# A change to a kernel

A Trainium2 kernel in Tile. Each change is traced through the code before it is run; then its result is given, and at the end why.

## The inputs

From the reference program:

~~~python
D_MODEL = 1024
BATCH = 1
SEQ = 256
DEPTH = 2
HEAD_DIM = 64
D_MIX = D_MODEL
D_CONV = D_MIX // 4
D_SSM = D_MIX // 4
D_SB = D_MIX // 4
D_NSA = D_MIX - D_CONV - D_SSM - D_SB
CONV_WIDTH = 3
SSM_GROUP = 16
SSM_N_GROUPS = D_SSM // SSM_GROUP
SSM_STATE = 64
SSM_DT_MIN = 1e-3
SSM_DT_MAX = 1e-1
SSM_MAX_RE = -1e-4
SB_HEADS = D_SB // HEAD_DIM
NSA_HEADS = D_NSA // HEAD_DIM
NSA_KV_HEADS = 2
NSA_HPG = NSA_HEADS // NSA_KV_HEADS
CMP_LEN = 32
CMP_STRIDE = 16
CMP_HIDDEN = 4 * HEAD_DIM
SLC_BLOCK = 64
SLC_TOPK = 16
WINDOW = 512
FORCE_BONUS = 1e4
NEG_INF = -1e30
Q_BLOCK = 128
ROPE_THETA = 10000.0
RMS_EPS = 1e-6
D_FF = 7 * D_MODEL // 2
N_EXPERTS = 8
TOP_K = 2
N_DENSE = (DEPTH + 1) // 2
N_MOE = DEPTH // 2
N_CONV_COLS = 3 * D_CONV
N_SSM_COLS = D_SSM
N_SB_COLS = 3 * D_SB
N_NSA_KV_COLS = 6 * NSA_KV_HEADS * HEAD_DIM
N_NSA_COLS = D_NSA + N_NSA_KV_COLS + 3 * NSA_HEADS
N_IN = N_CONV_COLS + N_SSM_COLS + N_SB_COLS + N_NSA_COLS
~~~

The reference program's inputs, by name, type and shape:

~~~text
x: float32 [1, 256, 1024]
c: float32 [1, 1024]
positions: int32 [1, 256]
ada_w: float32 [2, 1024, 6144]
ada_b: float32 [2, 6144]
norm_mix_g: float32 [2, 1024]
norm_ffn_g: float32 [2, 1024]
w_in: float32 [2, 1024, 2828]
w_out: float32 [2, 1024, 1024]
conv_w: float32 [2, 3, 256]
ssm_lam_re: float32 [2, 16, 64]
ssm_lam_im: float32 [2, 16, 64]
ssm_b_re: float32 [2, 16, 64, 16]
ssm_b_im: float32 [2, 16, 64, 16]
ssm_c_re: float32 [2, 16, 16, 64]
ssm_c_im: float32 [2, 16, 16, 64]
ssm_d: float32 [2, 256]
ssm_log_dt: float32 [2, 16]
ssm_w_glu: float32 [2, 256, 256]
nsa_q_norm_g: float32 [2, 64]
nsa_k_norm_g: float32 [2, 64]
cmp_pos_k: float32 [2, 32, 64]
cmp_pos_v: float32 [2, 32, 64]
cmp_k_w1: float32 [2, 2048, 256]
cmp_k_w2: float32 [2, 256, 64]
cmp_v_w1: float32 [2, 2048, 256]
cmp_v_w2: float32 [2, 256, 64]
ffn_w_gate: float32 [1, 1024, 3584]
ffn_w_up: float32 [1, 1024, 3584]
ffn_w_down: float32 [1, 3584, 1024]
moe_router: float32 [1, 1024, 8]
moe_w_gate: float32 [1, 8, 1024, 3584]
moe_w_up: float32 [1, 8, 1024, 3584]
moe_w_down: float32 [1, 8, 3584, 1024]
~~~

## The kernel

This version passes the check below. Parts that the changes do not touch are left out, as marked.

~~~python
import math
from contextlib import ExitStack
import numpy as np
import concourse.bass as bass
import concourse.tile as tile
from concourse import mybir
from concourse._compat import with_exitstack
F32 = mybir.dt.float32
F32R = mybir.dt.float32r
I32 = mybir.dt.int32
AF = mybir.ActivationFunctionType
OP = mybir.AluOpType
AX = mybir.AxisListType
PSUM = bass.MemoryType.PSUM
T, D, E = 256, 1024, 8
KD = D // 128
NT = T // 128
CAP = 96
PI = math.pi
MAGIC = 12582912.0
C1 = 6.28125
C2 = 2.0 * math.pi - 6.28125
INV_FREQ = [
# ... lines 24 to 31 left out
def _fields(spec):
    off, out = 0, {}
    for n, w in spec:
        out[n] = (off, w)
        off += w
    return out, off
SP, NSP = _fields([("gmix", 8), ("gffn", 8), ("bcol", 48), ("conv", 6), ("d8", 8), ("posk", 16), ("posv", 16),
                   ("qg", 64), ("kg", 64), ("gatew", 96), ("bre", 128), ("bim", 128), ("cre", 128), ("cim", 128),
                   ("kw2", 128), ("vw2", 128), ("wglu", 512), ("router", 256)])
CS, NCS = _fields([("ident", 128), ("tri", 128), ("negtri", 128), ("caus", 128), ("cmpadd", 32), ("cmpmul", 32),
                   ("iota", 128), ("invf", 32), ("tie", 64), ("j", 64), ("sel4", 4), ("hm", 4), ("sel8", 8)])
def consts():
    c = np.zeros((128, NCS), np.float32)
    p = np.arange(128)[:, None]
    f = np.arange(128)[None, :]
    def put(n, v):
        o, w = CS[n]
        c[:, o:o + w] = v
    put("ident", p == f)
    put("tri", p < f)
    put("negtri", -(p >= f).astype(np.float32))
    put("caus", np.where(f <= p, 0.0, -1e30))
    t = np.concatenate([p, p + 128], 1)[:, :, None]
    n = np.arange(16)[None, None, :]
    ok = (16 * n + 31 <= t) & (n < 15)
    put("cmpadd", np.where(ok, 0.0, -1e30).reshape(128, 32))
    put("cmpmul", ok.reshape(128, 32))
    put("iota", np.broadcast_to(f, (128, 128)))
    put("invf", np.asarray(INV_FREQ, np.float32)[None, :])
    e = np.arange(8)
    put("tie", (e[None, :] < e[:, None]).astype(np.float32).reshape(1, 64))
    put("j", np.arange(64)[None, :])
    put("sel8", p % 32 == np.arange(8)[None, :])
    put("hm", p // 16 == np.arange(4)[None, :])
    put("sel4", p == 32 * np.arange(4)[None, :])
    return c
def lay_out(I):
    g = {k: np.ascontiguousarray(v) for k, v in I.items()}
    o = {}
    o["x"] = np.ascontiguousarray(g["x"].reshape(T, KD, 128).transpose(2, 1, 0))
    o["cc"] = np.ascontiguousarray(g["c"].reshape(KD, 128).T)
    pos = g["positions"].reshape(T)
    n = np.minimum(16 * np.arange(16) + 31, T - 1)
    o["pos"] = np.ascontiguousarray(np.stack([pos[:128], pos[128:], pos[np.tile(n, 8)]], 1))
# ... lines 76 to 78 left out
    gt = np.concatenate([2816 + h * 3 + np.arange(3) for h in hp])
    perm = np.concatenate([np.arange(768, 1024), kv[0], kv[1], nq, kv[2], kv[4], np.arange(1536, 1792), kv[3], kv[5],
                           np.arange(1024, 1536), np.arange(256, 768), np.arange(0, 256)])
    o["w_in"] = blocks(g["w_in"][:, :, perm])
    o["s5p"] = np.ascontiguousarray(np.stack([
        np.stack([state_cols(g["ssm_lam_re"][l]), state_cols(g["ssm_lam_im"][l]),
                  state_cols(np.broadcast_to(g["ssm_log_dt"][l][:, None], (16, 64)))], 1)
        for l in range(2)], 1))
    sp = []
    for l in range(2):
        f = {}
        f["gmix"] = g["norm_mix_g"][l].reshape(KD, 128).T
        f["gffn"] = g["norm_ffn_g"][l].reshape(KD, 128).T
        f["bcol"] = g["ada_b"][l].reshape(48, 128).T
        f["conv"] = g["conv_w"][l].reshape(3, 2, 128).transpose(2, 1, 0).reshape(128, 6)
        f["d8"] = np.tile(g["ssm_d"][l].reshape(8, 32).T, (4, 1))
        f["posk"] = g["cmp_pos_k"][l].reshape(16, 128).T
        f["posv"] = g["cmp_pos_v"][l].reshape(16, 128).T
        f["qg"] = np.broadcast_to(g["nsa_q_norm_g"][l], (128, 64))
        f["kg"] = np.broadcast_to(g["nsa_k_norm_g"][l], (128, 64))
        f["gatew"] = g["w_in"][l][:, gt].reshape(KD, 128, 12).transpose(1, 0, 2).reshape(128, 96)
        for a, b in (("bre", "ssm_b_re"), ("bim", "ssm_b_im")):
            f[a] = g[b][l].reshape(8, 128, 16).transpose(1, 0, 2).reshape(128, 128)
        for a, b in (("cre", "ssm_c_re"), ("cim", "ssm_c_im")):
            f[a] = g[b][l].transpose(0, 2, 1).reshape(8, 128, 16).transpose(1, 0, 2).reshape(128, 128)
        f["kw2"] = g["cmp_k_w2"][l].reshape(2, 128, 64).transpose(1, 0, 2).reshape(128, 128)
        f["vw2"] = g["cmp_v_w2"][l].reshape(2, 128, 64).transpose(1, 0, 2).reshape(128, 128)
        f["wglu"] = g["ssm_w_glu"][l].reshape(2, 128, 256).transpose(1, 0, 2).reshape(128, 512)
        rw = np.zeros((128, KD, 32), np.float32)
        rw[:, :, :E] = g["moe_router"][0].reshape(KD, 128, E).transpose(1, 0, 2)
        f["router"] = rw.reshape(128, 256)
        sp.append(np.concatenate([np.asarray(f[n], np.float32) for n in SP], 1))
    o["sp"] = np.ascontiguousarray(np.stack(sp))
    ada = g["ada_w"].reshape(2, 4, 2, 128, 6, D).transpose(0, 4, 1, 3, 2, 5)
    o["ada_w"] = ada.reshape(2, 6, 4, 128, 2 * D)
    for hf in range(2):
        h = ada[0, :2, ..., hf * 512:hf * 512 + 512]
        o["ada_w"][0, hf] = h.transpose(1, 2, 3, 0, 4).reshape(4, 128, 2 * D)
    for n in ("w_out", "ffn_w_down", "moe_w_down"):
        o[n] = rows(g[n].reshape(-1, D), 2, D)
    for n in ("cmp_k_w1", "cmp_v_w1"):
        o[n] = rows(g[n].reshape(-1, 256), 8, 256)
    for n in ("moe_w_gate", "moe_w_up"):
        o[n] = np.ascontiguousarray(g[n][0].reshape(E, 2, 4, 128, 7, 512).transpose(0, 4, 1, 3, 2, 5))
    o["ffn_w_gate"], o["ffn_w_up"] = blocks(g["ffn_w_gate"]), blocks(g["ffn_w_up"])
    o["cst"] = consts()
    return o
def blocks(w):
    n = w.shape[0]
    return np.ascontiguousarray(w.reshape(n, KD, 128, -1, 256).transpose(0, 3, 2, 1, 4))
def rows(w, k, n):
    return np.ascontiguousarray(w.reshape(-1, k, 128, n).transpose(0, 2, 1, 3))
def state_cols(a):
    return np.ascontiguousarray(a).reshape(8, 128).T
RAW, WH, WL, NS2 = 9, 4, 3, 11
NB, NA, PREP, AT = 4, 2, 2, 12
@with_exitstack
def trunk(ctx: ExitStack, tc: tile.TileContext, I, out):
    nc = tc.nc
    V, S, G, PE = nc.vector, nc.scalar, nc.gpsimd, nc.tensor
    sb = ctx.enter_context(tc.tile_pool(name="sb", bufs=1))
    ps = ctx.enter_context(tc.tile_pool(name="ps", bufs=1, space=PSUM))
    cnt = [0]
    NPS = {"ps": 2, "acc": 6}
    def nm(n):
        cnt[0] += 1
        return f"{n}_{cnt[0]}"
    def st(shape, tag, bufs=1, dt=F32):
        return sb.tile(shape, dt, tag=tag, bufs=bufs, name=nm(tag))
    def s2(shape, dt=F32):
        return st(shape, "s2", NS2, dt)
    def bank(tag="acc"):
        return ps.tile([128, 512], F32, tag=tag, bufs=NPS[tag], name=nm(tag))
    def ts(o, a, s1, s2=None, op0=OP.mult, op1=None, eng=None):
        if s2 is None:
            (eng or V).tensor_scalar(o, a, s1, None, op0=op0)
        else:
            (eng or V).tensor_scalar(o, a, s1, s2, op0=op0, op1=op1)
    def tt(o, a, b, op=OP.mult):
        return V.tensor_tensor(o, a, b, op=op)
    def stt(o, a, s, b, op0=OP.mult, op1=OP.add):
        return V.scalar_tensor_tensor(o, a, s, b, op0=op0, op1=op1)
    def act(o, a, f, **k):
        S.activation(o, a, f, **k)
    cc = st([128, KD], "cc")
    nc.sync.dma_start(cc, I["cc"])
# ... lines 165 to 174 left out
    def C(n):
        o, w = CS[n]
        return cst[:, o:o + w]
    ident = C("ident")
    sps = {}
    NSA = SP["bcol"][0] + SP["bcol"][1]
    def load_sp(l):
        sps[l] = st([128, 2048], "sp")[:, :NSP - NSA]
        nc.sync.dma_start(sps[l], I["sp"][l, :, NSA:])
    def P(l, n, lo=0, hi=None):
        o, w = SP[n]
        s_, o = (spa[:, l], o) if o < NSA else (sps[l], o - NSA)
        return s_[:, o + lo:o + (w if hi is None else hi)]
    ones = st([128, 1], "ones")
    V.memset(ones, 1.0)
# ... lines 190 to 195 left out
    mix = st([128, 2048], "mix")
    KEPT, _ = _fields([("KT", 1024), ("s5_bb", 256), ("kcn", 128), ("sc", 128), ("rc", 96), ("rs", 96), ("hk", 64), ("s5_LP", 160), ("s5_cf", 32)])
    def kept(n, *shape):
        o, w = KEPT[n]
        names = " ".join("abcd"[:len(shape)])
        return mix[:, o:o + w].rearrange(f"p ({names}) -> p {names}", **dict(zip("abcd", shape)))
    spare = []
    def raw():
        if not spare:
            return st([128, 2048], "raw", RAW)
        spare.append(spare.pop(0))
        return st([128, 2048], spare[-1], RAW if spare[-1] == "raw" else 1)
    def load(src, a, b):
        r = raw()
        v = r[:, :a * b].rearrange("p (a b) -> p a b", a=a)
        nc.sync.dma_start(v, src)
        return v
    def split(v):
        shp = list(v.shape)
        n = shp[1] * shp[2]
        hi = st([128, 1024], "wh", WH, F32R)
        lo = st([128, 1024], "wl", WL, F32R)
        h = hi[:, :n].rearrange("p (a b) -> p a b", a=shp[1])
        w = lo[:, :n].rearrange("p (a b) -> p a b", a=shp[1])
        act(h, v, AF.Copy)
        tt(w, v, h.bitcast(F32), OP.subtract)
        return h, w
    def stream(src):
        a, b = src.shape[1], src.shape[2]
        v = load(src, a, b)
        step = max(1, 1024 // b)
        for k0 in range(0, a, step):
            h, w = split(v[:, k0:k0 + step])
            for k in range(step):
                yield k0 + k, h[:, k], w[:, k]
    def mm3(o, lh, ll, rh, rl, start, stop):
        PE.matmul(o, lh, rh, start=start, stop=False, skip_group_check=True)
        PE.matmul(o, lh, rl, start=False, stop=False, skip_group_check=True)
        return PE.matmul(o, ll, rh, start=False, stop=stop, skip_group_check=True)
    cond = st([128, KD], "cond")
    act(cond, cc, AF.Silu)
    mod = {}
    def run(*gens):
        for g in gens:
            for _ in g:
                pass
    def drive(main, sides):
        for _ in main:
            for g in list(sides):
                if next(g, 0) == 0:
                    sides.remove(g)
        while sides:
            for g in list(sides):
                if next(g, 0) == 0:
                    sides.remove(g)
    def ada_col(l, j, tag):
        accs = s2([128, 512]), s2([128, 512])
        for h in range(4):
            v = ada_load(l, j, h)
            for k in range(2):
                c = h * 2 + k
                for q in range(2):
                    w = v[:, k, q * 512:(q + 1) * 512]
                    if c:
                        stt(accs[q], w, cond[:, c:c + 1], accs[q])
                    else:
                        ts(accs[q], w, cond[:, :1])
            yield
        p = bank()
        for q in range(4):
            PE.matmul(p[32 * q:32 * q + 32, :256], ones.to_broadcast([128, 32]), accs[q // 2][:, (q % 2) * 256:(q % 2 + 1) * 256],
                      start=True, stop=True, skip_group_check=True)
        turn_row(l, j, tag, p)
        yield
    early = {}
    def ada_load(l, j, h):
        return load(I["ada_w"][l, j, h].rearrange("p (k f) -> p k f", k=2), 2, D)
    def turn_row(l, j, tag, p):
        r = s2([128, 2, 128])
        act(r.rearrange("p a b -> p (a b)"), p[:, :256], AF.Copy)
        for h in range(2):
            PE.matmul(p[:, 256 + h * 4:260 + h * 4], r[:, h], C("sel4"), start=True, stop=True, skip_group_check=True)
        m = mod[l, j] = st([128, KD], tag, 2 if tag == "c_gf" else 1)
        tt(m.rearrange("p (q h) -> p h q", h=2), p[:, 256:264].rearrange("p (h q) -> p h q", h=2),
           P(l, "bcol", j * 8, j * 8 + 8).rearrange("p (q h) -> p h q", h=2), OP.add)
    def ada_pe(l, j, tag):
        p = bank("ps" if (l, j) in early else "acc")
        for h in range(4):
            v = early[l, j][h] if (l, j) in early else ada_load(l, j, h)
            for k in range(2):
                for q in range(4):
                    PE.matmul(p[32 * q:32 * q + 32, :256], cond[:, h * 2 + k:h * 2 + k + 1].to_broadcast([128, 32]), v[:, k, q * 256:(q + 1) * 256],
                              start=(h == 0 and k == 0), stop=(h == 3 and k == 1), skip_group_check=True)
            yield
        turn_row(l, j, tag, p)
        yield
    def ada_half(l, hf):
        if not hf:
            mod[l, 0], mod[l, 1] = st([128, KD], "c_sh"), st([128, KD], "c_sc")
        p = bank()
        for h in range(4):
            v = load(I["ada_w"][l, hf, h].rearrange("p (k f) -> p k f", k=2), 2, D).rearrange("p k (j f) -> p k j f", j=2)
            for k in range(2):
                for q in range(4):
                    PE.matmul(p[32 * q:32 * q + 32, :256], cond[:, h * 2 + k:h * 2 + k + 1].to_broadcast([128, 32]),
                              v[:, k, q // 2, (q % 2) * 256:(q % 2 + 1) * 256],
                              start=(h == 0 and k == 0), stop=(h == 3 and k == 1), skip_group_check=True)
        r = s2([128, 2, 128])
        act(r.rearrange("p a b -> p (a b)"), p[:, :256], AF.Copy)
        for h in range(2):
            PE.matmul(p[:, 256 + h * 4:260 + h * 4], r[:, h], C("sel4"), start=True, stop=True, skip_group_check=True)
        for j in range(2):
            c = hf * 4
# ... lines 309 to 311 left out
    def row_of(col):
        r = []
        for h in range(2):
            dg = s2([128, 512])
            tt(dg.rearrange("p (c n) -> p c n", c=4), ident[:, None, :].to_broadcast([128, 4, 128]),
               col[:, h * 4:h * 4 + 4, None].to_broadcast([128, 4, 128]))
            p = bank()
            PE.matmul(p, ones.to_broadcast([128, 128]), dg, start=True, stop=True)
            q = s2([128, 512])
            act(q, p, AF.Copy)
            r.append(q)
        return r
    def reduce2pi(r, a, n):
        ts(n, a, 1.0 / (2 * PI), MAGIC, OP.mult, OP.add)
        ts(n, n, MAGIC, None, OP.subtract)
        stt(r, n, -C1, a)
        stt(r, n, -C2, r)
        ts(r, r, PI, -PI, OP.min, OP.max)
    def sincos(s, c, r, n):
        stt(n, r, -1.0, r, OP.mult, OP.max)
        act(s, r, AF.Sin)
        act(c, n, AF.Sin, scale=-1.0, bias=hpi[:, :1])
    s5w = {}
    def s5_prep(l):
# ... lines 336 to 340 left out
        RT = s2([128, 8, 64])
# ... lines 342 to 347 left out
        cr, ci = cf[:, l, 0, :, None].to_broadcast(v16), cf[:, l, 1, :, None].to_broadcast(v16)
        for q, (a, b) in enumerate(((br, cr), (bi, ci), (bi, cr), (br, ci))):
            tt(tmp[q][:, 0], a, b)
        tt(bb[:, 0], tmp[0][:, 0], tmp[1][:, 0], OP.subtract)
# ... lines 352 to 385 left out
        BT = st([128, 2, 8, 128], "xt", 2)
# ... lines 387 to 398 left out
        KT = kept("KT", 8, 128)
# ... lines 400 to 411 left out
    def rstd(src_ss, n, width, scale):
        ms = st([128, n], "ms", 2)
        pn = src_ss.shape[0]
        m = ms[:pn, :width]
        ts(m, src_ss, scale, 1e-6, OP.mult, OP.add)
        G.tensor_tensor(m, m, mhalf[:pn, :width], op=OP.pow)
        return ms
    def scales(between=None):
        p = bank()
        for k2 in range(KD // 2):
# ... lines 422 to 430 left out
        pt = tokens(p, "sel8", 1)
# ... lines 432 to 438 left out
    def tokens(p, sel, n):
        w = st([128, T], "k1", 3)
        act(w, p[:, :T], AF.Copy)
        pt = bank()
        for t in range(NT):
            newest[:] = [PE.matmul(pt[:, t * n:t * n + n], w[:, t * 128:(t + 1) * 128], C(sel)[:, :n], start=True, stop=True)]
        return pt
    def gain(l, which, scale, lo=0, hi=KD):
        gs = st([128, KD], "gs", 2)
        ts(gs[:, lo:hi], scale[:, lo:hi], 1.0, None, OP.add)
        tt(gs[:, lo:hi], gs[:, lo:hi], P(l, which, lo, hi))
        return gs
    def gained(gs, lo=0, hi=KD):
        u = {}
        for k2 in range(lo // 2, hi // 2):
            u[k2] = s2([128, 2, T])
            for kk in range(2):
                k = 2 * k2 + kk
                ts(u[k2][:, kk], x[:, k], gs[:, k:k + 1])
        return u
    def norm(l, which, shift, scale, old=None, lo=0, hi=KD):
        gs = gain(l, which, scale, lo, hi)
        rB, ah, al = old or (scales()[0], st([128, KD, T], "ah", 1, F32R), st([128, KD, T], "al", 1, F32R))
        u = gained(gs, lo, hi)
        for k2 in range(lo // 2, hi // 2):
            tt(u[k2], u[k2], rB[:, None, :].to_broadcast([128, 2, T]))
            for kk in range(2):
                k = 2 * k2 + kk
                act(ah[:, k], u[k2][:, kk], AF.Identity, bias=shift[:, k:k + 1])
                last = stt(al[:, k], u[k2][:, kk], shift[:, k:k + 1], ah[:, k].bitcast(F32), OP.add, OP.subtract)
        return rB, ah, al, last.ins
    def hop(n, l):
        for _ in range(1 + PAUSE.get((n, l), 0)):
            yield
    PAUSE = {('stick0', 0): 1, ('s52', 1): 3, ('compress4', 1): 6, ('rope_norm0', 1): 2, ('s51', 1): 4, ('stick3', 1): 4, ('compress3', 1): 3, ('sparse5', 0): 2, ('compress0', 0): 1, ('s58', 0): 4, ('compress4', 0): 3, ('conv_v0', 0): 1, ('extra0', 0): 2, ('s51', 0): 1, ('rope_norm1', 0): 4, ('rope0', 0): 4, ('gates0', 0): 7, ('s57', 0): 1, ('sparse1', 0): 1}
    ORDER = (6, 7, 4, 5, 8, 9, 10)
    def mixer(l, ah, al, extra=(), second=None, ahead=None):
# ... lines 476 to 478 left out
        def put_y(k, full):
            act(yh[:, k], full, AF.Copy)
            tt(yl[:, k], full, yh[:, k].bitcast(F32), OP.subtract)
        def prod(c, token, lo=0, hi=KD, tag="ps"):
            if not lo:
                bk[c] = bank(tag)
# ... lines 485 to 495 left out
        bk = {}
        R = {}
# ... lines 498 to 516 left out
        def s5():
            cT, sT, RT, Cs, BT, KT = s5w[l]
            U = s2([128, 8, 64])
# ... lines 520 to 529 left out
            W = [bank(), bank()]
# ... lines 531 to 534 left out
            W = [w.rearrange("p (i j) -> p i j", i=8) for w in W]
# ... lines 536 to 547 left out
            H = [s2([128, 8, 64]) for _ in range(2)]
# ... lines 549 to 606 left out
        def compress():
# ... lines 608 to 657 left out
            yield
        def rope_norm(dst, src, tabs, g, tmp):
            pn, n = src.shape[0], src.shape[1]
            xg, m1, m2 = tmp
# ... lines 662 to 691 left out
        def evac(c, name, scale, eng):
            R[name] = s2([128, 2, T])
            if eng == "act":
                act(fl(R[name]), bk[c], AF.Copy, scale=scale)
            else:
                V.tensor_copy(fl(R[name]), bk[c])
            yield
        def diag(a):
            d = a.rearrange("p (b n) -> p b n", b=3)[:, ::2]
            G.affine_select(d, d, pattern=[[0, 2], [1, 128]], base=0, channel_multiplier=-1, compare_op=OP.is_gt, fill=0.0)
# ... lines 702 to 736 left out
        def sticks():
            po = bank()
            gens = [stick(h, po) for h in range(4)]
            live = []
            while gens or live:
                if gens and len(live) < 2:
                    live.append(gens.pop(0))
                for g in list(live):
                    if next(g, 0) == 0:
                        live.remove(g)
                yield
# ... lines 748 to 796 left out
        def head(o, pov, pcT):
# ... lines 798 to 827 left out
            for j in range(2):
# ... lines 829 to 836 left out
                else:
                    V.tensor_copy(pTs, pT[:, :384])
                probs.append(pTs)
                yield
            PE.matmul(od, vc[:, o], pcT, start=True, stop=False, skip_group_check=True)
            for j in range(2):
                v = slice(j * 128 + g * 64, j * 128 + g * 64 + 64)
                pTs = probs[2 + j]
                PE.matmul(od, nv[:, 0, v], pTs[:, :256], start=False, stop=False, skip_group_check=True)
                PE.matmul(od[:, 128:], nv[:, 1, v], pTs[:, 256:384], start=False, stop=(j == 1), skip_group_check=True)
            yield
        def conv_v():
            R["cv"] = []
            for c in range(2):
                cv = st([128, T + 2], "cv", 2)
                V.memset(cv[:, 0:2], 0.0)
                tt(cv[:, 2:], bk[9][:, c * T:(c + 1) * T], R["gc"][:, c])
                R["cv"].append(cv)
            yield from hop("conv_v0", l)
            yv = R["yv"] = s2([128, 2, T])
            for c in range(2):
                w = lambda i: P(l, "conv", c * 3 + i, c * 3 + i + 1)
                cv = R["cv"][c]
                ts(yv[:, c], cv[:, 2:], w(2))
# ... lines 861 to 863 left out
        def conv_y():
            yv = R["yv"]
            tt(fl(yv), bk[10], fl(yv))
            for c in range(2):
                put_y(c, yv[:, c])
            yield
        sides = []
        def main():
            lo = [0] * 4
            if second:
                steps = second()
                for c in range(NB):
                    if c == NA:
                        next(steps)
                    run(prod(c, c > 1, 0, 4, "ps" if c < 2 else "acc"))
                    lo[c] = 4
                run(steps)
            yield from prod(0, False, lo[0])
            sides.append(gates())
            sides.append(s5())
            yield from prod(1, False, lo[1])
            sides.append(compress())
            yield from prod(2, True, lo[2])
            sides.append(rope(2, "qT", "qg"))
            yield from prod(3, True, lo[3])
            sides.append(rope(3, "kT", "kg"))
            did = set()
            for c in ORDER:
                yield from prod(c, c in (4, 5))
                did.add(c)
                if c in EV:
                    run(evac(c, *EV[c]))
                if c in (4, 6, 7) and did >= {4, 6, 7}:
                    sides.append(sticks())
                if c == 5:
                    sides.append(sparse())
                if c in (8, 9) and did >= {8, 9}:
                    sides.append(conv_v())
                if c == 10:
                    sides.append(conv_y())
        EV = {6: ("sq", 0.125, "act"), 7: ("sk", 1.0, "dve"), 4: ("sv", 1.0, "act"), 5: ("nv", 1.0, "act"),
              8: ("gc", 1.0, "act")}
        for g in extra:
            sides.append(g)
        drive(main(), sides)
        ahead()
        acc = [bank() for _ in range(4)]
        order = (2, 0, 1, 3)
        for n, k2 in enumerate(order):
            for kk, h, w in stream(I["w_out"][4 * l + k2]):
                k = k2 * 2 + kk
                product_T(acc, h, w, yh[:, k], yl[:, k], n == 0 and kk == 0, n == 3 and kk == 1)
        return acc
    def product_T(acc, h, w, rh, rl, start, stop):
        for c in range(KD):
            d = slice(c * 128, c * 128 + 128)
            mm3(acc[c // 2][:, (c % 2) * T:(c % 2 + 1) * T], h[:, d], w[:, d], rh, rl, start and c % 2 == 0, stop)
    def residual(acc, gate):
        for c in range(KD):
            i = stt(x[:, c], acc[c // 2][:, (c % 2) * T:(c % 2 + 1) * T], gate[:, c:c + 1], x[:, c])
    def ffn(l, ah, al, extra, ahead):
        acc = [bank() for _ in range(4)]
        wg, wu = I["ffn_w_gate"][0], I["ffn_w_up"][0]
        pend = []
        def down():
            k0, hh, hl = pend.pop(0)
            for c, h, w in stream(I["ffn_w_down"][k0 // 2]):
                k = k0 + c
                product_T(acc, h, w, hh[:, c * T:(c + 1) * T], hl[:, c * T:(c + 1) * T], k == 0, k == 27)
        def main():
            for f2 in range(14):
                if f2 == AT:
                    ahead()
                bk = []
                for src in (wg, wu):
                    p = bank("ps")
                    for k, h, w in stream(src[f2]):
                        for c in range(2):
                            cs = slice(c * 128, c * 128 + 128)
                            mm3(p[:, c * T:(c + 1) * T], h[:, cs], w[:, cs], ah[:, k], al[:, k], k == 0 and c == 0,
                                k == KD - 1)
                    bk.append(p)
                    yield
                sg = s2([128, 2 * T])
                act(sg, bk[0], AF.Silu)
                tt(sg, bk[1], sg)
                hh = s2([128, 2 * T], F32R)
                hl = s2([128, 2 * T], F32R)
                act(hh, sg, AF.Copy)
                tt(hl, sg, hh.bitcast(F32), OP.subtract)
                if pend:
                    down()
                    yield
                pend.append((f2 * 2, hh, hl))
            down()
            yield
        drive(main(), [extra])
        return acc
    def router(l, shift, scale):
# ... lines 963 to 969 left out
        dg = st([32, E], "dg8")
        ts(dg, ident[:32, :E], p[:32, :1])
        PE.matmul(p[:, 8:16], ones[:32].to_broadcast([32, 128]), dg, start=True, stop=True)
        shR = st([128, E], "shR")
        V.tensor_copy(shR, p[:, 8:16])
        routing.append((gs, gsR, shR))
        yield
    routing = []
    def moe(l, shift, fill):
        gs, gsR, shR = routing[0]
        pl = bank()
        for k in range(KD):
            q = 32 * (k % 4)
            PE.matmul(pl[q:q + 32, :T], gsR[:, k], x[:, k], start=k < 4, stop=k > 3, skip_group_check=True)
        part = [pl]
        rB, r = scales(lambda: part.append(tokens(pl, "sel8", 8)))
        pl = part[1]
        lg = st([128, NT, E], "lg")
# ... lines 988 to 991 left out
        y = st([128, NT, D], "yB")
        def turned(src, t, q):
            p = bank()
            for c in range(4):
                PE.transpose(p[:, c * 128:(c + 1) * 128], src[:, q * 4 + c, t * 128:(t + 1) * 128], ident)
            return p
        ee = [128, NT, E, E]
# ... lines 999 to 1017 left out
        pp = bank()
        PE.matmul(pp[:, :16], C("tri"), sel.rearrange("p t e -> p (t e)"), start=True, stop=False, skip_group_check=True)
        PE.matmul(pp[:, 8:16], ones.to_broadcast([128, 128]), sel[:, 0], start=False, stop=True, skip_group_check=True)
        sl = st([128, NT, E], "sl")
        stt(sl, pp[:, :16].rearrange("p (t e) -> p t e", t=NT), 1.0, sel, OP.add, OP.mult)
        ts(sl, sl, -1.0, None, OP.add)
        aT = st([128, KD, T], "xt", 2)
        for k2 in range(KD // 2):
            u = s2([128, 2, T])
            tt(u, x[:, 2 * k2:2 * k2 + 2], rB[:, None, :].to_broadcast([128, 2, T]))
            for kk in range(2):
                k = 2 * k2 + kk
                if kk:
                    act(aT[:, k], u[:, kk], AF.Identity, scale=gs[:, k:k + 1], bias=shift[:, k:k + 1])
                else:
                    ts(aT[:, k], u[:, kk], gs[:, k:k + 1], shift[:, k:k + 1], OP.mult, OP.add)
        for q in range(2):
            d = slice(q * 512, q * 512 + 512)
            for t in range(NT):
                p = turned(aT, t, q)
                act(ahi[:, t, d], p, AF.Copy)
                tt(alo[:, t, d], p, ahi[:, t, d].bitcast(F32), OP.subtract)
        def slots(e, off):
            So = st([128, NT, CAP], "cv", 2, F32R)
            for t in range(NT):
                ts(So[:, t], C("iota")[:, :CAP], off[:, t, e:e + 1], None, OP.is_equal)
            return So
        def gather(e, off):
            So = slots(e, off)
            XT = st([128, KD, CAP], "xt", 2)
            for k4 in range(2):
                p = bank("ps")
                for kk in range(4):
                    c = slice((k4 * 4 + kk) * 128, (k4 * 4 + kk + 1) * 128)
                    for n, src in enumerate((ahi, alo)):
                        for t in range(NT):
                            PE.matmul(p[:, kk * CAP:(kk + 1) * CAP], src[:, t, c], So[:, t],
                                      start=(n == 0 and t == 0), stop=(n == 1 and t == NT - 1))
                act(XT[:, k4 * 4:k4 * 4 + 4].rearrange("p a b -> p (a b)"), p[:, :4 * CAP], AF.Copy)
            ST = st([128, T], "k1", 3)
            p = bank("ps")
            for t in range(NT):
                PE.transpose(p[:CAP, t * 128:(t + 1) * 128], So[:, t].bitcast(F32), ident)
            act(ST[:CAP], p[:CAP, :T], AF.Copy)
            return XT, ST
        def scatter(e, ye, ST, part=(0, 1)):
            for q in part:
                d = slice(q * 512, q * 512 + 512)
                for t in range(NT):
                    p = bank("ps")
                    PE.matmul(p, ST[:CAP, t * 128:(t + 1) * 128], ye[q][:CAP], start=True, stop=True)
                    stt(y[:, t, d], p, ge[:, t, e:e + 1], y[:, t, d])
        def send():
            for q in range(2):
                d = slice(q * 512, q * 512 + 512)
                for t in range(NT):
                    nc.sync.dma_start(out[t * 128:(t + 1) * 128, d], y[:, t, d])
        wg, wu, wd = I["moe_w_gate"], I["moe_w_up"], I["moe_w_down"]
        ROUNDS = (((0, 0), (1, 0), (2, 0), (0, 2)), ((0, 1), (1, 1), (2, 1), (0, 3)), ((1, 2), (2, 2), (1, 3), (2, 3)))
        def hidden(e, u, XT, between=None):
            fbs = (2 * u, 2 * u + 1) if u < 3 else (6,)
            n = 512 if u < 3 else 256
            bk = [bank() for _ in range(3)]
            for k4 in range(2):
                ld = [load(src[e, fb, k4], 4, 512) for fb in fbs for src in (wg, wu)]
                if u < 3:
                    blocks_ = ld
                else:
                    blocks_ = [v[:, :, h * 256:h * 256 + 256] for h in range(2) for v in ld]
                for kk in range(4):
                    k = k4 * 4 + kk
                    for r, jobs in enumerate(ROUNDS):
                        for j, (g, b_) in enumerate(jobs):
                            PE.matmul(bk[r][32 * j:32 * j + 32, :n], XT[:, k, 32 * g:32 * g + 32], blocks_[b_][:, kk],
                                      start=(k == 0), stop=(k == KD - 1), skip_group_check=True)
                if between and not k4:
                    between()
            h0, h1 = s2([128, 512]), s2([128, 512])
            act(h0[:, :n], bk[0][:, :n], AF.Silu)
            tt(h0[:, :n], bk[1][:, :n], h0[:, :n])
            act(h1[64:, :n], bk[2][:64, :n], AF.Silu)
            tt(h1[64:, :n], bk[2][64:, :n], h1[64:, :n])
            return h0, h1, n
        def turn(h0, h1, n):
            t0, t1 = s2([128, 4, 128]), s2([128, 4, 64])
            m = n // 128
            p = bank("ps")
            for c in range(m):
                PE.transpose(p[:, c * 128:(c + 1) * 128], h0[:, c * 128:(c + 1) * 128], ident)
            act(t0[:, :m].rearrange("p a b -> p (a b)"), p[:, :n], AF.Copy)
            p = bank("ps")
            for c in range(m):
                PE.transpose(p[:, c * 64:(c + 1) * 64], h1[64:, c * 128:(c + 1) * 128], ident[64:, 64:])
            act(t1[:, :m].rearrange("p a b -> p (a b)"), p[:, :m * 64], AF.Copy)
            return t0, t1
        def down(e, u, t0, t1, acc):
            for half in range(2):
                m = 4 if u < 3 else 2
                row = 14 * e + 4 * u + half * m // 2
                for c in range(m):
                    if c % 2 == 0:
                        v = load(wd[row + c // 2], 2, D)
                    lhs = [t0[:, c, 32 * g:32 * g + 32] for g in range(3)]
                    if half:
                        lhs = [t0[:, c, 96:], t1[:, c, :32], t1[:, c, 32:]]
                    first, last = u == 0 and half == 0 and c == 0, u == 3 and half == 1 and c == m - 1
                    for r in range(3):
                        o = acc[r // 2][:, (r % 2) * 256:(r % 2) * 256 + 256]
                        for j in range(4):
                            g, q = (j, r) if j < 3 else (r, 3)
                            PE.matmul(o[32 * j:32 * j + 32], lhs[g], v[:, c % 2, q * 256:q * 256 + 256],
                                      start=first and r != 1, stop=last, skip_group_check=True)
        def gated(acc):
            ye = [s2([128, 512]) for _ in range(2)]
            tt(ye[0][:96], acc[0][:96], gB[0][:96])
            tt(ye[1][:96, :256], acc[1][:96, :256], gB[1][:96, :256])
            for r in range(3):
                tt(ye[1][32 * r:32 * r + 32, 256:], acc[r // 2][96:, (r % 2) * 256:(r % 2) * 256 + 256], gB[1][96:, 256:])
            return ye
        spare[:] = ["raw"] * RAW + ["yA", "sp", "mix"]
        nxt = gather(0, sl)
        fill()
        gB = []
        late = {}
        def unhurried():
            gB.extend(row_of(mod[l, 5]))
            pc = bank("ps")
            for t in range(NT):
                PE.matmul(pc[:, :E], ones.to_broadcast([128, 128]), sel[:, t], start=(t == 0), stop=(t == NT - 1))
            most = st([128, 1], "most")
            V.tensor_reduce(most, pc[:, :E], axis=AX.X, op=OP.max)
            mosti = st([128, 1], "mosti", dt=I32)
            V.tensor_copy(mosti, most)
            late["fullest"] = nc.values_load(mosti[:1, :1], min_val=0, max_val=T)
            for q in range(2):
                for t in range(NT):
                    act(y[:, t, q * 512:(q + 1) * 512], turned(x, t, q), AF.Copy)
        prev = None
        done = None
        for e in range(E):
            XT, ST = nxt
            acc = [bank() for _ in range(2)]
            for u in range(4):
                got = []
                h = hidden(e, u, XT, (lambda: got.extend(turn(*prev[2]))) if prev else None)
                if done and u == 1:
                    scatter(*done)
                    done = None
                if prev:
                    down(*prev[:2], *got, prev[3])
                    if prev[1] == 3:
                        done = (prev[0], gated(prev[3]), prev[4])
                prev = (e, u, h, acc, ST)
                if e == 0 and u == 0:
                    unhurried()
                if u == 2 and e + 1 < E:
                    nxt = gather(e + 1, sl)
        got = turn(*prev[2])
        down(*prev[:2], *got, acc)
        scatter(E - 1, gated(acc), ST)
        send()
        def beyond(e, off):
            XT, ST = gather(e, off)
            acc = [bank() for _ in range(2)]
            for fb in range(7):
                pr = []
                for src in (wg, wu):
                    p = bank()
                    for k4 in range(2):
                        v = load(src[e, fb, k4], 4, 512)
                        for kk in range(4):
                            k = k4 * 4 + kk
                            PE.matmul(p[:CAP], XT[:, k], v[:, kk], start=(k == 0), stop=(k == KD - 1))
                    pr.append(p)
                sg = s2([128, 512])
                act(sg[:CAP], pr[0][:CAP], AF.Silu)
                tt(sg[:CAP], pr[1][:CAP], sg[:CAP])
                pt = bank("ps")
                for c in range(4):
                    PE.transpose(pt[:, c * CAP:(c + 1) * CAP], sg[:CAP, c * 128:(c + 1) * 128], ident[:CAP, :CAP])
                hT = s2([128, 512])
                act(hT[:, :4 * CAP], pt[:, :4 * CAP], AF.Copy)
                for c2 in range(2):
                    v = load(wd[14 * e + 2 * fb + c2], 2, D)
                    for c in range(2):
                        k = fb * 4 + c2 * 2 + c
                        for q in range(2):
                            PE.matmul(acc[q][:CAP], hT[:, (2 * c2 + c) * CAP:(2 * c2 + c + 1) * CAP],
                                      v[:, c, q * 512:(q + 1) * 512], start=(k == 0), stop=(k == 27))
            ye = [s2([128, 512]) for _ in range(2)]
            for q in range(2):
                tt(ye[q][:CAP], acc[q][:CAP], gB[q][:CAP])
            scatter(e, ye, ST)
        for n in range(1, -(-T // CAP)):
            with tc.If(late["fullest"] > n * CAP):
                off = st([128, NT, E], "sl2")
                ts(off, sl, -float(n * CAP), None, OP.add)
                for e in range(E):
                    beyond(e, off)
                send()
    def chain(*gens):
        for g in gens:
            yield from g
    def small_params(l):
        load_sp(l)
        yield
    old = scales()[0], st([128, KD, T], "ah", 1, F32R), st([128, KD, T], "al", 1, F32R)
    posf = st([128, 3], "posf")
    V.tensor_copy(posf, posi)
    rc = kept("rc", 3, 32)
    rs = kept("rs", 3, 32)
    ra, rn = s2([128, 3, 32]), s2([128, 3, 32])
    tt(ra, C("invf")[:, None, :].to_broadcast([128, 3, 32]), posf[:, :, None].to_broadcast([128, 3, 32]))
    reduce2pi(ra, ra, rn)
    sincos(rs, rc, ra, rn)
    w3 = [128, 2, 8]
    def small(n):
        return st(w3, "s5_" + n)
    lre, lim, ldt = s5p[:, :, 0], s5p[:, :, 1], s5p[:, :, 2]
    re_, e_, n_, r_, p_ = small("re"), small("e"), small("n"), small("r"), small("p")
    ni = st(w3, "s5_ni", dt=I32)
    def exp_exact(o, a):
        ts(r_, a, -120.0, 88.0, OP.max, OP.min)
        ts(n_, r_, 1.4426950408889634, MAGIC, OP.mult, OP.add)
        ts(n_, n_, MAGIC, None, OP.subtract)
        stt(r_, n_, -0.693359375, r_)
        stt(r_, n_, 2.12194440e-4, r_)
        ts(p_, r_, 1.0 / 5040, 1.0 / 720, OP.mult, OP.add)
        for c in (1.0 / 120, 1.0 / 24, 1.0 / 6, 0.5, 1.0, 1.0):
            tt(p_, p_, r_)
            ts(p_, p_, c, None, OP.add)
        ts(n_, n_, 127.0, 0.0, OP.add, OP.max)
        V.tensor_copy(ni, n_)
        ts(ni, ni, 23, None, OP.logical_shift_left)
        tt(o, p_, ni.bitcast(F32))
# ... lines 1253 to 1264 left out
    LP = kept("s5_LP", 2, 2, 5, 8)
# ... lines 1266 to 1276 left out
    LB = st([128, 2, 2, 4, 8], "s5_LB")
# ... lines 1278 to 1304 left out
    with tc.issue_after(i):
        for _ in range(PREP):
            next(prep)
    def second():
        ada_half(0, 1)
        yield
        i = norm(0, "gmix", mod[0, 0], mod[0, 1], old, 4, KD)[3]
        with tc.issue_after(i):
            run(prep)
    tags = ["c_sh", "c_sc", "c_g", "c_shf", "c_scf", "c_gf"]
    def ada(l, j):
        return (ada_col if (l, j) in DVE else ada_pe)(l, j, tags[j])
    DVE = [(1, 0), (1, 1), (1, 2), (1, 4)]
    phase = [[(0, 2), (0, 3), (0, 4)], [0] + DVE, []]
    between = [[(0, 5)], [(1, 3)], [(1, 5)]]
    def extras(i):
        def later():
            yield from router(1, mod[1, 3], mod[1, 4])
        def pause():
            yield from hop("extra0", i)
        gens = [pause()] + [ada(*u) if u else chain(small_params(1), s5_prep(1)) for u in phase[i]]
        return chain(*gens, later()) if i == 2 else chain(*gens)
    def ahead(i):
        for u in between[i]:
            early[u] = [ada_load(*u, h) for h in range(4)]
    def fill(i):
        with tc.issue_after(newest[0].ins) if i == 2 else ExitStack():
            for u in between[i]:
                run(ada(*u))
    acc = mixer(0, *old[1:], [extras(0)], second, lambda: ahead(0))
    residual(acc, mod[0, 2])
    a = norm(0, "gffn", mod[0, 3], mod[0, 4])
    fill(0)
    acc = ffn(0, *a[1:3], extras(1), lambda: ahead(1))
    residual(acc, mod[0, 5])
    a = norm(1, "gmix", mod[1, 0], mod[1, 1])
    fill(1)
    acc = mixer(1, *a[1:3], [extras(2)], None, lambda: ahead(2))
    residual(acc, mod[1, 2])
    moe(1, mod[1, 3], lambda: fill(2))
def kernel(**inputs):
    import concourse.bacc as _bacc
# ... lines 1347 to 1350 left out
    for name, a in laid.items():
        arrays[f"in_{name}_dram"] = a
        aps[name] = nc.dram_tensor(f"in_{name}_dram", a.shape, mybir.dt.from_np(a.dtype), kind="ExternalInput").ap()
    out = nc.dram_tensor("out_0_dram", (T, D), mybir.dt.float32, kind="ExternalOutput").ap()
# ... lines 1355 to 1359 left out
~~~

## The check

Each version is built for the chip and then run in the instruction-level simulator with its race detector on. The run must end, and the outputs must be finite and agree with the reference within bounds. A version can fail by a data race, a semaphore race, a deadlock, NaN or inf, wrong values, a read of memory that it has not written, or a refusal by the build. The simulator fills memory that was never written with NaN and refuses most reads of bytes that still belong to an earlier tile. Tile gives a tile its slot at its first write; tiles of one tag take their slots in the order in which the code first writes them, while other ready work may be reordered; a deadlock over slots is found when the kernel is built. The race detector takes semaphore waits and drains, with what follows from them, as order. Queue order serves between TensorE's matmuls and transposes, except in the row-tile case below; on another engine it does not order a compute instruction's write after an earlier compute instruction's read, whatever the distance. It also counts as data races, when nothing orders them, two engines on one PSUM bank and 32-partition quadrant, reads included; two matmuls from different row tiles of one tiling mode into one bank and quadrant; and two Pool instructions in which different Q7 cores both read or both write the same 16 partitions, the cores being counted from each operand's start partition. A wait on an engine's compute instruction covers its earlier compute instructions. Most reads of SBUF or PSUM bytes last written under another tensor's name are refused, padding included.

## Change 1, to the kernel above

~~~diff
--- before.py
+++ after.py
@@ -118,8 +118,11 @@
         o[n] = rows(g[n].reshape(-1, D), 2, D)
     for n in ("cmp_k_w1", "cmp_v_w1"):
         o[n] = rows(g[n].reshape(-1, 256), 8, 256)
-    for n in ("moe_w_gate", "moe_w_up"):
-        o[n] = np.ascontiguousarray(g[n][0].reshape(E, 2, 4, 128, 7, 512).transpose(0, 4, 1, 3, 2, 5))
+    gu = np.stack([g["moe_w_gate"][0], g["moe_w_up"][0]], 2).reshape(E, KD, 128, 2, 3584)
+    o["moe_w_in"] = np.ascontiguousarray(
+        gu[..., :3072].reshape(E, KD, 128, 2, 3, 2, 512).transpose(0, 4, 1, 2, 5, 3, 6)).reshape(E, 3, KD, 128, 4, 512)
+    o["moe_w_end"] = np.ascontiguousarray(
+        gu[..., 3072:].reshape(E, 4, 2, 128, 2, 2, 256).transpose(0, 1, 3, 2, 5, 4, 6)).reshape(E, 4, 128, 8, 256)
     o["ffn_w_gate"], o["ffn_w_up"] = blocks(g["ffn_w_gate"]), blocks(g["ffn_w_up"])
     o["cst"] = consts()
     return o
@@ -1072,26 +1075,24 @@
                 d = slice(q * 512, q * 512 + 512)
                 for t in range(NT):
                     nc.sync.dma_start(out[t * 128:(t + 1) * 128, d], y[:, t, d])
-        wg, wu, wd = I["moe_w_gate"], I["moe_w_up"], I["moe_w_down"]
+        wi, we, wd = I["moe_w_in"], I["moe_w_end"], I["moe_w_down"]
         ROUNDS = (((0, 0), (1, 0), (2, 0), (0, 2)), ((0, 1), (1, 1), (2, 1), (0, 3)), ((1, 2), (2, 2), (1, 3), (2, 3)))
-        def hidden(e, u, XT, between=None):
-            fbs = (2 * u, 2 * u + 1) if u < 3 else (6,)
+        def hidden(e, u, XT, step=None):
             n = 512 if u < 3 else 256
             bk = [bank() for _ in range(3)]
-            for k4 in range(2):
-                ld = [load(src[e, fb, k4], 4, 512) for fb in fbs for src in (wg, wu)]
+            for k in range(KD):
                 if u < 3:
-                    blocks_ = ld
-                else:
-                    blocks_ = [v[:, :, h * 256:h * 256 + 256] for h in range(2) for v in ld]
-                for kk in range(4):
-                    k = k4 * 4 + kk
-                    for r, jobs in enumerate(ROUNDS):
-                        for j, (g, b_) in enumerate(jobs):
-                            PE.matmul(bk[r][32 * j:32 * j + 32, :n], XT[:, k, 32 * g:32 * g + 32], blocks_[b_][:, kk],
-                                      start=(k == 0), stop=(k == KD - 1), skip_group_check=True)
-                if between and not k4:
-                    between()
+                    v = load(wi[e, u, k], 4, 512)
+                elif k % 2 == 0:
+                    w = load(we[e, k // 2], 8, 256)
+                if u == 3:
+                    v = w[:, k % 2 * 4:k % 2 * 4 + 4]
+                for r, jobs in enumerate(ROUNDS):
+                    for j, (g, b_) in enumerate(jobs):
+                        PE.matmul(bk[r][32 * j:32 * j + 32, :n], XT[:, k, 32 * g:32 * g + 32], v[:, b_],
+                                  start=(k == 0), stop=(k == KD - 1), skip_group_check=True)
+                if step:
+                    step(k)
             h0, h1 = s2([128, 512]), s2([128, 512])
             act(h0[:, :n], bk[0][:, :n], AF.Silu)
             tt(h0[:, :n], bk[1][:, :n], h0[:, :n])
@@ -1111,8 +1112,8 @@
             act(t1[:, :m].rearrange("p a b -> p (a b)"), p[:, :m * 64], AF.Copy)
             return t0, t1
         def down(e, u, t0, t1, acc):
+            m = 4 if u < 3 else 2
             for half in range(2):
-                m = 4 if u < 3 else 2
                 row = 14 * e + 4 * u + half * m // 2
                 for c in range(m):
                     if c % 2 == 0:
@@ -1127,6 +1128,7 @@
                             g, q = (j, r) if j < 3 else (r, 3)
                             PE.matmul(o[32 * j:32 * j + 32], lhs[g], v[:, c % 2, q * 256:q * 256 + 256],
                                       start=first and r != 1, stop=last, skip_group_check=True)
+                    yield
         def gated(acc):
             ye = [s2([128, 512]) for _ in range(2)]
             tt(ye[0][:96], acc[0][:96], gB[0][:96])
@@ -1152,62 +1154,40 @@
             for q in range(2):
                 for t in range(NT):
                     act(y[:, t, q * 512:(q + 1) * 512], turned(x, t, q), AF.Copy)
-        prev = None
-        done = None
+        steps = []
+        def finish(e, u, h, acc, ST):
+            yield
+            t = turn(*h)
+            yield
+            yield from down(e, u, *t, acc)
+            if u == 3:
+                ye = gated(acc)
+                yield
+                for q in range(2):
+                    scatter(e, ye, ST, [q])
+                    yield
+        def step(k):
+            if steps and next(steps[0], 0) == 0:
+                steps.pop(0)
+                if steps:
+                    next(steps[0])
         for e in range(E):
             XT, ST = nxt
             acc = [bank() for _ in range(2)]
             for u in range(4):
-                got = []
-                h = hidden(e, u, XT, (lambda: got.extend(turn(*prev[2]))) if prev else None)
-                if done and u == 1:
-                    scatter(*done)
-                    done = None
-                if prev:
-                    down(*prev[:2], *got, prev[3])
-                    if prev[1] == 3:
-                        done = (prev[0], gated(prev[3]), prev[4])
-                prev = (e, u, h, acc, ST)
+                h = hidden(e, u, XT, step)
+                steps.append(finish(e, u, h, acc, ST))
                 if e == 0 and u == 0:
                     unhurried()
                 if u == 2 and e + 1 < E:
                     nxt = gather(e + 1, sl)
-        got = turn(*prev[2])
-        down(*prev[:2], *got, acc)
-        scatter(E - 1, gated(acc), ST)
+        run(*steps)
         send()
         def beyond(e, off):
             XT, ST = gather(e, off)
             acc = [bank() for _ in range(2)]
-            for fb in range(7):
-                pr = []
-                for src in (wg, wu):
-                    p = bank()
-                    for k4 in range(2):
-                        v = load(src[e, fb, k4], 4, 512)
-                        for kk in range(4):
-                            k = k4 * 4 + kk
-                            PE.matmul(p[:CAP], XT[:, k], v[:, kk], start=(k == 0), stop=(k == KD - 1))
-                    pr.append(p)
-                sg = s2([128, 512])
-                act(sg[:CAP], pr[0][:CAP], AF.Silu)
-                tt(sg[:CAP], pr[1][:CAP], sg[:CAP])
-                pt = bank("ps")
-                for c in range(4):
-                    PE.transpose(pt[:, c * CAP:(c + 1) * CAP], sg[:CAP, c * 128:(c + 1) * 128], ident[:CAP, :CAP])
-                hT = s2([128, 512])
-                act(hT[:, :4 * CAP], pt[:, :4 * CAP], AF.Copy)
-                for c2 in range(2):
-                    v = load(wd[14 * e + 2 * fb + c2], 2, D)
-                    for c in range(2):
-                        k = fb * 4 + c2 * 2 + c
-                        for q in range(2):
-                            PE.matmul(acc[q][:CAP], hT[:, (2 * c2 + c) * CAP:(2 * c2 + c + 1) * CAP],
-                                      v[:, c, q * 512:(q + 1) * 512], start=(k == 0), stop=(k == 27))
-            ye = [s2([128, 512]) for _ in range(2)]
-            for q in range(2):
-                tt(ye[q][:CAP], acc[q][:CAP], gB[q][:CAP])
-            scatter(e, ye, ST)
+            for u in range(4):
+                run(finish(e, u, hidden(e, u, XT), acc, ST))
         for n in range(1, -(-T // CAP)):
             with tc.If(late["fullest"] > n * CAP):
                 off = st([128, NT, E], "sl2")
~~~

### Trace

1. The diff, hunk by hunk.
 - `lay_out`: `moe_w_gate` and `moe_w_up` are replaced by `moe_w_in` (E,3,8,128,4,512) and `moe_w_end` (E,4,128,8,256).
 - `hidden`: one load per `k` (for u=3 one per two `k`; tag `raw`, later `yA`/`sp`/`mix`), matmuls into three `acc` banks, and `step(k)` after each `k`.
 - `down`: becomes a generator that yields after every `c`.
 - Main loop: the `prev`/`done` hand-over becomes a queue `steps` of `finish` generators. It touches tags `s2` (11 slots), `ps` (2), `acc` (6), `k1` (3) and `xt` (2).
 - `beyond`: now uses `hidden` and `finish`.

2. Does `moe_w_in` carry the right weights? The first reshape gives axes e, k, p, src, u, fb, 512. The transpose `(0, 4, 1, 2, 5, 3, 6)` gives e, u, k, p, fb, src, 512, so the block index is 2*fb+src. The old list `for fb in fbs for src in (wg, wu)` had the same order. `load(wi[e, u, k], 4, 512)` takes [128,4,512], that is 2048 columns of a raw tile. This closes.

3. `moe_w_end`: axes e, k2, kk, p, src, h, 256 become e, k2, p, kk, h, src, 256, so the index is 4*kk+2*h+src. `w[:, k % 2 * 4:k % 2 * 4 + 4]` picks h*2+src, which matches the old `for h in range(2) for v in ld`. For u=3, `n`=256 fits. `w` is loaded at even `k` and is still bound at the odd one. This closes.

4. Matmul flags: `start=(k == 0)` and `stop=(k == KD - 1)` are unchanged per bank and quadrant. In `down`, `first and r != 1` is unchanged, and the order of its matmuls among themselves is unchanged. Interleaved hidden matmuls go to other tiles, which have other banks. This closes.

5. Generator protocol. `next(steps[0], 0)` returns None at a yield and 0 at the end, so `== 0` detects only the end. On an end, the next generator gets its first call in the same `step`. `run(*steps)` drains what is left. How many calls does one `finish` need?
 - u<3: #1 is the bare yield, #2 is `turn`, #3 to #10 are the eight yields of `down` (2 halves, m=4), and the 11th call ends. The ending call is also #1 of the next, so the period is 10 calls.
 - u=3: #1, #2 `turn`, #3 to #6 `down` (m=2), #7 `gated`, #8 and #9 the scatters, and the 10th call ends. The period is 9.
 - One expert therefore needs 10+10+10+9 = 39 calls.

6. Supply: each `hidden` makes 8 calls, or 32 per expert. During hidden 0 (e=0, u=0) `steps` is empty. Number the hiddens i=4e+u. When hidden i has made its calls, 8i have been made in total. Generator F(4e+u) performs its `turn` at call 2+39e+10u.
 - First trips: after hidden 1 (8 calls), F0 is at #8 with two down units left. Calls 9 and 10 finish them, and call 11 ends F0 and starts F1. F1 turns at call 12.
 - F2 starts at call 21 and F3 at 31. F3 ends at call 40, which starts F4. Yet hidden 4 has given only 32 calls. The queue falls behind by 7 calls per expert.

7. Does the backlog break the `ST` ring (`k1`, 3 slots)? ST(e+3) is written after hidden 4(e+2)+2, at 32e+80 calls. ST(e) is last read at call 39+39e. For e=4 that is 195 against 208, so the read comes first. `xt` is read only inside hidden, so its two slots do not feel the lag. Both close.

8. Does it break the `acc` banks? The pair for e+1 is first written only when F(4(e+1)) reaches `down`, after `gated` on the pair for e. One pair plus three `bk` tiles is five of six. This closes.

9. Does it break `s2`? Each hidden writes `h0, h1 = s2([128, 512]), s2([128, 512])`, and the only readers after that are the transposes in `turn`. `gB.extend(row_of(mod[l, 5]))` keeps two more `s2` tiles (`q` in `row_of`) alive through every `gated`. That leaves 9 of the 11 slots. `turn` itself first writes `t0, t1` from `s2`, later in code order than the waiting `h` tiles. Counting pairs not yet turned when h(i) is written, its own included:
 - i=4: 32 calls. F2 turned at 22 and F3 at 32. Only h(4) is pending. Fine.
 - i=16: 128 calls. F12 turned at 2+117=119, and F13 turns at 129. Pending are 13 to 16, four pairs, 8 slots plus 2. Fits without `t` tiles; the pair t(12) must drain first.
 - i=23: 184 calls. F18 turned at 178, and F19 turns at 188. Pending are 19 to 23, five pairs, 10 plus 2 = 12.
 - i=27 (e=6, u=3): 216 calls. F21 turned at 2+195+10=207, and F22 turns at 217. Pending are 22 to 27, six pairs, 12 plus 2 = 14.

10. Could reordering rescue it? At i=23 perhaps: the transposes of h0(19) and h1(19) need only `ps` banks, so the scheduler may run them early and free two slots. At i=27 the same trick frees h0(22) and h1(22) into the two `ps` banks. Both banks then stay held until `act(t0...)` and `act(t1...)` read them. Those write `s2` tiles that come after h(27) in code order, so they cannot take a slot first. The transposes of F23 need a third `ps` bank and cannot start.
 The count is five pairs (23 to 27), 10 tiles, plus the two `gB` tiles, which is 12 against 11. Draining t(21) or any `ye` is already assumed. h(27) waits for a slot, and every release waits for t0(22), which waits behind h(27). The cycle stands on every schedule.

11. Correction to a possible objection: the `gB` tiles cannot be dropped early, because `gated` for every later expert reads `gB[0]` and `gB[1]`, and those calls come after h(27). Tiles held by left-out lines could only add to the count.

12. Remaining places. In `beyond`, `run(finish(e, u, hidden(e, u, XT), acc, ST))` drains at once, so there is no backlog there. In it, `XT` columns 0 to 95 are all written by `gather`. `scatter(e, ye, ST, [q])` adds the two halves to disjoint `d` columns. No fault is met here.

13. Weighing: layout, indices, flags, `k1`, `xt` and banks all close. The unbalanced pace, 39 calls needed against 32 given, piles up `h` tiles until the 11 `s2` slots cannot hold what code order demands, at the latest at e=6, u=3. That cycle is found when the kernel is built, before any run. The forecast is a deadlock over slots.

Verdict before the run: it deadlocks (chance of passing: 4 in 100).

### Result

The version deadlocked.

~~~text
DeadlockException: Deadlock detected!
Tile s2_1518_12332 (needed by I-12340, InstActivation from kernel.py::165) is waiting for a slot of tag 's2' of pool 'sb' (bufs=11); all of that tag's slots are held by s2_1008_7108, s2_1011_7114, s2_1446_11550, s2_1447_11551, s2_1466_11763, s2_1467_11764, s2_1483_11988, s2_1484_11989, s2_1505_12238, s2_1506_12239, s2_1517_12331.
Tile yA_1562_12746 (needed by I-12747, InstDMACopy from kernel.py::214) is waiting for a slot of tag 'yA' of pool 'sb' (bufs=1); all of that tag's slots are held by yA_1541_12519.
Tile sp_1563_12760 (needed by I-12761, InstDMACopy from kernel.py::214) is waiting for a slot of tag 'sp' of pool 'sb' (bufs=1); all of that tag's slots are held by sp_1542_12533.
Tile mix_1564_12786 (needed by I-12787, InstDMACopy from kernel.py::214) is waiting for a slot of tag 'mix' of pool 'sb' (bufs=1); all of that tag's slots are held by mix_1547_12561.
Tile acc_1530_12456 (needed by I-12464, InstMatmult from kernel.py::1092) is waiting for a slot of tag 'acc' of pool 'ps' (bufs=6); all of that tag's slots are held by acc_1341_10463, acc_1342_10464, acc_1509_12246, acc_1510_12247, acc_1511_12248, acc_1529_12455.
Tile raw_1558_12678 (needed by I-12679, InstDMACopy from kernel.py::214) is waiting for a slot of tag 'raw' of pool 'sb' (bufs=9); all of that tag's slots are held by raw_1525_12409, raw_1532_12458, raw_1535_12479, raw_1538_12499, raw_1548_12575, raw_1549_12589, raw_1550_12615, raw_1551_12629, raw_1557_12652.
If the tiles on a line above must be live at the same time, raise bufs= for their tag or give some of them another tag.
  line 1335, in kernel: with tile.TileContext(nc, schedule_with_timeline_sim=True) as tc:
~~~

## Trying a fix

Steps 6 and 9 found it: 39 calls against 32. Here s2_1518 is t1 of F19, turned inside hidden 24; h20 to h23 hold s2_1446 to s2_1506, gB s2_1008 and s2_1011, t0 s2_1517. The per-c yield in down is at fault; fewer yields let each generator finish within the following hidden.

~~~diff
--- before.py
+++ after.py
@@ -1129,5 +1129,6 @@
                             PE.matmul(o[32 * j:32 * j + 32], lhs[g], v[:, c % 2, q * 256:q * 256 + 256],
                                       start=first and r != 1, stop=last, skip_group_check=True)
-                    yield
+                    if c % 2:
+                        yield
         def gated(acc):
             ye = [s2([128, 512]) for _ in range(2)]
~~~

down now yields four times for u<3 and twice for u=3. A finish then ends on call 7, or on call 8 for u=3, inside the next hidden's 8 calls, so no queue forms. When h is written only the two gB tiles stay live beside it, and turn plus gated stay under 11. The acc count is at most one pair plus three. Matmul order inside down and all flags stay. The remaining risk is a numeric or race fault that the build failure hid. Chance of passing: 90 in 100.

The patched version passed the check.

The run confirms that two `c` per call leave no backlog that the build refuses, and the forecast's hidden numeric or race fault did not appear; the patched version was not run on a chip. The patch cures the fault. It gives up the finest interleaving: `down` now issues two `c` units after one `k`, and for u<3 the last call does nothing. Another place to mend is `step`, which could make more calls.

## Why change 1 failed

The rule is that of the check: Tile gives a slot at the first write, in code order within a tag, while other ready work may be reordered, so a tile whose reader comes later in the code and cannot run early keeps its slot. A calls-per-round deficit of such a queue therefore turns into held slots as far as the deferred readers cannot run early. Before the change `turn` ran inside the next `hidden` and `down` after it, before the one following, so at most one pair waited.

In the stop that was met, expert 5's first pair is freed only by its own `turn`. The `ps` banks of that `turn` come after those of expert 4's `scatter`, which waits through `gated` and `down` for `t1`.

On a chip. The build stops while the instructions are being ordered, so no program exists and nothing reaches a chip.

The trace in hindsight. The forecast was right. Steps 5, 6 and 9 decided it, and their counts of 39 calls needed against 32 given, with pairs piling up in `s2` beside two `gB` tiles, hold when recounted. Step 10's "At i=23 perhaps" is borne out: h(23) did get its slots. Its later account, that "every release waits for t0(22), which waits behind h(27)", is not the cycle met: the tile that waits is `t1` of e=4, u=3, in e=6, u=0, three hiddens before i=27. That step left out that `scatter`'s `ps` banks stand ahead of the next `turn`. Step 8's conclusion stands: the message shows all six `acc` held, the sixth by the following `hidden`, but the banks ahead of it wait for `t1` or for h(24) in `s2`, so that line follows from the wait on `s2`.

To carry over. When deferred work is moved into a queue advanced by fixed calls, compare calls needed with calls given per round and multiply the lag by the rounds; then count the tiles the backlog holds against the tag's slots, with tiles held throughout.
